# A change to a kernel

A Trainium2 kernel in raw Bass. Each change is traced through the code before it is run; then its result is given, and at the end why.

## The inputs

From the reference program:

~~~python
D_MODEL = 1024
BATCH = 1
SEQ = 1024
DEPTH = 1
A_HEADS = 4
A_HEAD_DIM = 64
A_WIDTH = A_HEADS * A_HEAD_DIM
A_DECAY_LORA = 64
A_ICL_LORA = 64
A_GATE_LORA = 128
A_LN_EPS = 64e-5
B_HEADS = 4
B_HEAD_DIM = 64
B_WIDTH = B_HEADS * B_HEAD_DIM
B_CONV = 4
B_CHUNK = 128
C_Q_HEADS = 8
C_KV_HEADS = 2
C_HEAD_DIM = 64
C_WIDTH = C_Q_HEADS * C_HEAD_DIM
C_KV_WIDTH = C_KV_HEADS * C_HEAD_DIM
WINDOW = 128
C_BLOCK = 128
N_BRANCH = 3
N_GROUPS = 4
EXPERTS_PER_GROUP = 8
N_EXPERTS = N_GROUPS * EXPERTS_PER_GROUP
TOP_K = 2
D_EXPERT = 512
MOE_BLOCK = 128
EPS = 1e-6
ADA_GATE_INIT = 0.5
A_SIZES = (A_WIDTH, A_WIDTH, A_WIDTH, A_DECAY_LORA, A_ICL_LORA, A_GATE_LORA)
A_SHIFT_WIDTH = sum(A_SIZES)
REST_SIZES = (B_WIDTH, B_WIDTH, B_WIDTH, B_WIDTH, B_HEADS, B_HEADS,
              C_WIDTH, C_KV_WIDTH, C_KV_WIDTH, N_BRANCH * D_MODEL)
N_IN = A_SHIFT_WIDTH + sum(REST_SIZES)
kernel_name = 'hybrid_rwkv7_mlstm_swa_hmoe_block'
~~~

The reference program's inputs, by name, type and shape:

~~~text
x: float32 [1, 1024, 1024]
c: float32 [1, 1024]
w_ada: float32 [1, 1024, 6144]
b_ada: float32 [1, 6144]
norm1_g: float32 [1, 1024]
norm2_g: float32 [1, 1024]
w_in: float32 [1, 1024, 5896]
mu_a: float32 [1, 1024]
w0_a: float32 [1, 256]
w2_a: float32 [1, 64, 256]
a0_a: float32 [1, 256]
a2_a: float32 [1, 64, 256]
g2_a: float32 [1, 128, 256]
kk_a: float32 [1, 256]
ka_a: float32 [1, 256]
rk_a: float32 [1, 4, 64]
lnx_g_a: float32 [1, 256]
lnx_b_a: float32 [1, 256]
conv_w_b: float32 [1, 4, 512]
conv_b_b: float32 [1, 512]
bi_b: float32 [1, 4]
bf_b: float32 [1, 4]
hn_g_b: float32 [1, 4, 64]
qn_g_c: float32 [1, 64]
kn_g_c: float32 [1, 64]
sink_c: float32 [1, 8]
w_br_a: float32 [1, 256, 1024]
w_br_b: float32 [1, 256, 1024]
w_br_c: float32 [1, 512, 1024]
w_out: float32 [1, 1024, 1024]
w_rg: float32 [1, 1024, 4]
b_rg: float32 [1, 4]
w_re: float32 [1, 1024, 32]
b_re: float32 [1, 32]
w_e_in: float32 [1, 32, 1024, 1024]
w_e_out: float32 [1, 32, 512, 1024]
~~~

## The kernel

This version passes the check below. Parts that the changes do not touch are left out, as marked.

~~~python
import concourse.bass as bass
from concourse import mybir
from contextlib import ExitStack
T, D = 1024, 1024
P = 128
NT, KT = T // P, D // P
H, N = 4, 64
CH = 8
NG, NE, TOPK, DE = 4, 32, 2, 512
CAP = 96
NX = (T * TOPK - 1) // CAP
NB = NE + NX
NBP = 56
QT = 32
EPS, A_EPS = 1e-6, 64e-5
KAPPA = 0.6065306597126334
BIG = 1e30
def hybrid_block(nc, I, out, dram):
# ... lines 19 to 25 stand in the diff
        PS = [ctx.enter_context(nc.psum_tensor(f"bank{i}", [P, 512], f32))[:, :] for i in range(8)]
        sems = {}
        def sem(name):
            if name not in sems:
                sems[name] = ctx.enter_context(nc.semaphore(name))
            return sems[name]
        def view(off, *dims):
            n = 1
            for d in dims:
                n *= d
            v = SB[:, off:off + n]
            if len(dims) == 2:
                v = v.rearrange("p (a b) -> p a b", a=dims[0])
            if len(dims) == 3:
                v = v.rearrange("p (a b c) -> p a b c", a=dims[0], b=dims[1])
            return v
# ... lines 42 to 46 left out
        TABLE, COUNTS, EXTRAS, X_TABLE = range(NT + 1, NT + 5)
# ... lines 48 to 64 left out
        KC = view(36864, 9 * P)
        VC = view(38016, 9, 2, 65)
        TMP0 = 39296
        CS = view(TMP0, 2, 9, 129)
        KK = view(TMP0 + 2322, 2, T)
        BA = view(TMP0 + 4370, 2, T)
        TMP1 = TMP0 + 6418
        RAW = [view(TMP1, 1028), view(TMP1 + 1028, 1028)]
        at = [TMP1 + 2056]
        def small(*dims):
# ... lines 75 to 77 left out
            v = view(at[0], *dims)
            at[0] += n
# ... lines 80 to 85 stand in the diff
        blk1 = small(P)
# ... lines 87 to 92 stand in the diff
        wr = small(KT, 36)
        br = small(36)
# ... lines 95 to 103 left out
        vrow = view(TMP0 + 1024, P)
# ... lines 105 to 209 left out
        r_lg = view(TMP0 + 4370, NT, 36)
        r0_ = [TMP0 + 4370 + 288]
        def rtmp(*dims):
            n = 1
            for d in dims:
                n *= d
            v = view(r0_[0], *dims)
            r0_[0] += n
            assert r0_[0] <= TMP1 + 1056
            return v
        r_gmx, r_gsum, r_l1, r_l2, r_te, r_w1, r_w2 = (rtmp(NT) for _ in range(7))
        r_gx, r_gv, r_gm, r_ga = rtmp(NG), rtmp(1), rtmp(NG), rtmp(NT, NG)
        r_v, r_rank = rtmp(NT, TOPK), rtmp(NT, TOPK)
        r_m, r_em, r_t = rtmp(NT, TOPK, NE), rtmp(NE), rtmp(TOPK, NE)
        r_mem, r_pre = rtmp(2, NE), rtmp(NT, NE)
# ... lines 225 to 231 stand in the diff
        def rank_bank(t):
# ... lines 233 to 239 stand in the diff
        WE = [[view(12288 * s + 4096 * j, 4, 1024) for j in range(3)] for s in range(2)]
        WX = [view(32768, 4, 1024), view(24576, 4, 1024), view(28672, 4, 1024)]
# ... lines 242 to 253 stand in the diff
            return nc.tensor.matmul(o, l, r, start=start, stop=stop)
        V, A, G, E = nc.vector, nc.scalar, nc.gpsimd, nc.tensor
        TT, TS, STT = V.tensor_tensor, V.tensor_scalar, V.scalar_tensor_tensor
# ... lines 257 to 261 left out
        w_brc = I["w_br_c"][0].rearrange("(a i q) n -> a q i n", a=2, q=N)
        x_t = I["x"][0].rearrange("(t p) n -> t p n", p=P)
# ... lines 264 to 270 stand in the diff
                ap = ap[0] if ap.shape[0] == 1 else ap.rearrange("a b -> (a b)")
            return ap.rearrange("(k p) -> k p", p=P)
# ... lines 273 to 277 left out
        for k, name in enumerate(("qn_g_c", "kn_g_c")):
# ... lines 279 to 290 left out
        slot_target = []
        for r in range(4):
# ... lines 293 to 299 stand in the diff
            (lnxg, I["lnx_g_a"].to_broadcast([P, 256])), (lnxb, I["lnx_b_a"].to_broadcast([P, 256])),
            (hng, I["hn_g_b"].rearrange("a h n -> a (h n)").to_broadcast([P, 256])),
# ... lines 302 to 304 left out
            (br[:, 0:4], I["b_rg"].to_broadcast([P, 4])), (br[:, 4:36], I["b_re"].to_broadcast([P, 32])),
            (sinkr, I["sink_c"].to_broadcast([P, CH])),
# ... lines 307 to 309 left out
        def _(sp):
# ... lines 311 to 321 left out
            def weights(r):
                if r == 1:
                    sp.wait_ge(sem("ada_sum"), 4)
                if r >= 2:
                    sp.wait_ge(sem("proj"), (8, 18)[r - 2])
# ... lines 327 to 343 left out
            def columns(dst, o, c):
                sp.dma_start(dst, w_in[:, :, ds(o + P * c, P)]).then_inc(sem("fill_w"), 16)
            def fill_columns(f):
                sp.dma_start(FWS[f % 2], w_in[:, :, ds((0, OFF_G)[f // NT] + P * (f % NT), P)]).then_inc(s_fill[f % 2], 16)
            def first_gate(c):
                sp.wait_ge(sem("ga_out"), 2 * c)
                sp.dma_start(ga_d[ds(c - 1, 1)].rearrange("o p n -> (o p) n"), ga_o).then_inc(sem("part_st"), 16)
            sp.wait_ge(sem("proj"), 26)
            fill_columns(0)
            fill_columns(1)
            sp.wait_ge(sem("proj"), 34)
# ... lines 355 to 361 left out
            sp.dma_start(FW, w_in[:, :, ds(OFF_G + 2 * D, P)]).then_inc(sem("small_in"), 16)
            first_gate(NT - 1)
            def weights_c(c, first=False):
                if not first:
                    columns(FW, OFF_G + 2 * D, c)
                for a in range(2):
                    sp.dma_start(FWC[64 * a:64 * a + 64], w_brc[a, :, :, ds(P * c, P)]).then_inc(sem("fill_w"), 16)
            def weights_b(c):
                sp.dma_start(FWB, w_in[:, :, ds(OFF_G + D + P * c, P)]).then_inc(sem("fill_wb"), 16)
                sp.dma_start(FBB, w_brb[:, :, ds(P * c, P)]).then_inc(sem("fill_wb"), 16)
# ... lines 372 to 384 left out
            for i in range(4):
                sp.dma_start(HT[:, 2 * i:2 * i + 2], ga_d[2 * i:2 * i + 2].rearrange("c p n -> p c n")).then_inc(m_in[i][0], 16)
# ... lines 387 to 389 left out
            sp.dma_start(gt1, gates_d[0:1, :].to_broadcast([P, D])).then_inc(sem("gate_in"), 16)
            sp.dma_start(gtb, I["b_ada"][:, 2 * D:3 * D].to_broadcast([P, D])).then_inc(sem("gate_in"), 16)
            for dst, src in ((gt2, gates_d[1:2, :]), (gt2b, I["b_ada"][:, 5 * D:6 * D])):
                sp.dma_start(dst[0:CAP, :], src[:, 0:768].to_broadcast([CAP, 768])).then_inc(sem("gate_in"), 16)
                for t in range(3):
                    sp.dma_start(dst[CAP:P, ts(t, 256)], src[:, 768:D].to_broadcast([QT, 256])).then_inc(sem("gate_in"), 16)
            def w_in_half(e, s, j):
                sp.dma_start(WE[s][j], I["w_e_in"][0, ds(e, 1), 512 * j:512 * j + 512, :]
                             .rearrange("a (p k) n -> p (a k) n", p=P)).then_inc(sem(f"win{s}{j}_in"), 16)
            def w_out_of(e, s):
                sp.dma_start(WE[s][2], I["w_e_out"][0, ds(e, 1)]
                             .rearrange("a (p k) n -> p (a k) n", p=P)).then_inc(sem(f"wout{s}_in"), 16)
# ... lines 402 to 417 left out
            for n, v in enumerate((sh2, sc2)):
                sp.dma_start(mods_d[n].rearrange("(k p) -> p k", p=P), v, allow_slow_non_contiguous=True).then_inc(sem("gate_in"), 16)
# ... lines 420 to 430 left out
            sp.wait_ge(sem("xs0_in"), 16)
# ... lines 432 to 459 left out
            sp.wait_ge(sem("router_dve"), EXTRAS)
            n_extra = sp.value_load(i_ex[0:1, NX:NX + 1], min_val=0, max_val=NX)
            sp.wait_ge(sem("y"), 2 * NE)
            with sp.If(n_extra > 0):
                with sp.Fori(0, NX) as j:
                    with sp.If(n_extra > j):
                        e = sp.value_load(i_ex[0:1, ds(j, 1)], min_val=0, max_val=NE - 1)
                        sp.wait_ge(sem("extra_go"), j + 1)
                        for k in range(2):
                            sp.dma_start(WE[0][k], I["w_e_in"][0, ds(e, 1), 512 * k:512 * k + 512, :]
                                         .rearrange("a (p k) n -> p (a k) n", p=P)).then_inc(sem("extra_w"), 16)
                        sp.dma_start(WE[0][2], I["w_e_out"][0, ds(e, 1)]
                                     .rearrange("a (p k) n -> p (a k) n", p=P)).then_inc(sem("extra_w"), 16)
                    with sp.Else():
# ... lines 474 to 479 stand in the diff
            def link(ins):
                chain[0] += 1
                ins.then_inc(sem("pool_step"), 1)
                pool.wait_ge(sem("pool_step"), chain[0])
# ... lines 484 to 521 left out
            link(G.memset(KC[:, 0:P], 0.0))
# ... lines 523 to 526 left out
            link(G.iota(i_tok, pattern=[[P, NT]], base=0, channel_multiplier=1))
            G.memset(eps24, 1e-24).then_inc(sem("setup_pool"), 1)
            pool.wait_ge(s_slot[0], slot_target[0])
            for i in range(4):
# ... lines 531 to 540 stand in the diff
                    pool.wait_ge(sem("b_num"), c)
                    pool.wait_ge(sem("b_wv"), c)
                G.tensor_copy(b_q, QK[:, 0:2, ts(c, P)])
                G.tensor_copy(b_v[:, :, 0:64], VO[:, ds(c, 1), 0:256].rearrange("p o (h n) -> p (o h) n", h=H))\
# ... lines 545 to 549 left out
            def attn(c, first=False):
                if not first:
                    pool.wait_ge(sem("c_scores"), c)
                G.tensor_copy(c_k, KC[:, ds(P * c, 2 * P)])
                G.tensor_copy(c_q, QC[:, :, ts(c, P)]).then_inc(sem("mix_staged"), 1)
            attn(0, True)
            with pool.Fori(1, NT) as c:
                attn(c)
            for c in range(NT):
                pool.wait_ge(sem("b_exp"), c + 1)
                G.tensor_tensor(b_e, b_e, U.unsqueeze(1).to_broadcast([P, H, P]), ALU.mult).then_inc(sem("b_masked"), 1)
                if c < NT - 1:
                    staged(c + 1)
            def by_tile(v):
# ... lines 564 to 570 stand in the diff
                    pool.wait_ge(sem("a_tr"), c)
                    pool.wait_ge(sem("a_lo"), 12 * c)
                G.tensor_copy(a_v, PA[:, 4:6, ts(c, P)]).then_inc(sem("mix_staged"), 1)
            def tmix(c, first=False):
# ... lines 575 to 581 left out
                for q in range(6):
                    for b in halves:
                        G.tensor_tensor(a_lo[q][b], a_sm[b, :, 0, b], lvl[b, q, b].unsqueeze(1).to_broadcast([N, H, N]),
# ... lines 585 to 615 left out
            for rows in e_xs:
                link(G.memset(rows, 0.0))
            pool.wait_ge(sem("router_dve"), TABLE)
            pool.wait_ge(sem("xn_st0"), 16 * NT // 2)
            pool.wait_ge(sem("xn_st1"), 16 * NT // 2)
            def gather(e, s, wait):
                if wait:
                    G.tensor_copy(i_ix[s], i_tab[:, ds(e, 1)]).then_inc(sem("ix_set"), 1)
                    pool.wait_ge(sem("ix_set"), e - 1)
                    pool.wait_ge(sem("xs_used"), e - 1)
                pool.sem_inc(sem("gather_go"), 1)
                pool.indirect_dma_start(out=e_xs[s][0:CAP], out_offset=None, in_=xn_d,
                                        in_offset=bass.IndirectOffsetOnAxis(ap=(i_ix[s] if wait else i_tab[:, e:e + 1])[0:CAP], axis=0),
                                        bounds_check=T - 1, oob_is_err=False)\
# ... lines 630 to 639 stand in the diff
            with pool.If(n_extra > 0):
                pool.wait_ge(sem("router_dve"), X_TABLE)
# ... lines 642 to 647 stand in the diff
                        pool.indirect_dma_start(out=e_xs[1][0:CAP], out_offset=None, in_=xn_d,
# ... lines 649 to 669 stand in the diff
            pe.wait_ge(sem("vecs_in"), 16 * len(vec_rows))
# ... lines 671 to 728 left out
            def group(width, operands, ready=None):
# ... lines 730 to 737 left out
                ins.then_inc(sem("proj"), 1)
# ... lines 739 to 975 left out
            def tmix(c, first=False):
# ... lines 977 to 1031 left out
                for h in range(H):
                    a, p = h % 2, h // 2
                    rows = slice(64 * a, 64 * a + 64)
                    mm(PS[3][rows, ts(p, P)], a_WU[:, h, 0:N], a_sm[:, h, 1, :])
                    ins = mm(PS[4][rows, ts(p, N)], a_WU[:, h, 0:N], a_tok[:, 0, ts(h, N)])
                for h in range(H):
                    a, p = h % 2, h // 2
                    rows = slice(64 * a, 64 * a + 64)
# ... lines 1040 to 1096 left out
            def ranks(t):
                pe.wait_ge(sem("router_dve"), t + 1)
# ... lines 1099 to 1104 left out
                mm(o, ones, r_pre[:, t], False, True).then_inc(sem("r_rank"), 1)
# ... lines 1106 to 1138 left out
            mm(PS[5][:, 0:NE], ones, r_pre[:, NT - 1], False, True).then_inc(sem("r_rank"), 1)
            table(NT - 1)
            pe.wait_ge(sem("router_dve"), COUNTS)
# ... lines 1142 to 1164 left out
            def step(e, s, w, turn):
                pe.wait_ge(sem(f"win{w}0_in"), 16 * turn + 16)
# ... lines 1167 to 1169 left out
                pe.wait_ge(sem(f"win{w}1_in"), 16 * turn + 16)
                first(s, WE[w], 1).then_inc(sem("win_used"), 1)
            def close(e, w, turn, hT=e_hT):
                pe.wait_ge(sem("e_hT"), e + 1)
                pe.wait_ge(sem(f"wout{w}_in"), 16 * turn + 16)
                pe.wait_ge(sem("y_out"), 2 * e)
                second(WE[w], hT)
            pe.wait_ge(sem("xs0_in"), 16)
# ... lines 1178 to 1196 left out
            pe.wait_ge(sem("y_out"), 4)
# ... lines 1198 to 1205 left out
            pe.wait_ge(sem("router_dve"), EXTRAS)
            n_extra = pe.value_load(i_ex[0:1, NX:NX + 1], min_val=0, max_val=NX)
            with pe.If(n_extra > 0):
# ... lines 1209 to 1213 left out
                pe.wait_ge(sem("router_dve"), X_TABLE)
                with pe.Fori(0, NX) as j:
                    with pe.If(n_extra > j):
# ... lines 1217 to 1225 left out
                        pe.wait_ge(sem("y_out"), 2 * (NE + j))
# ... lines 1227 to 1232 left out
        def _(act):
            chain = [0]
            def link(ins):
                chain[0] += 1
                ins.then_inc(sem("act_step"), 1)
                act.wait_ge(sem("act_step"), chain[0])
# ... lines 1239 to 1250 left out
            A.activation(ss[:, 0:4], ss[:, 0:4], ACT.Sqrt, scale=1.0 / D, bias=EPS).then_inc(sem("x_ss"), 1)
            act.wait_ge(sem("setup_dve"), VECS)
            link(A.activation(cond, cond, ACT.Silu))
            A.activation(condb, cond.unsqueeze(2).to_broadcast([P, 8, 32]), ACT.Copy).then_inc(sem("setup_act"), 1)
# ... lines 1255 to 1257 left out
            A.activation(ss[:, 4:8], ss[:, 4:8], ACT.Sqrt, scale=1.0 / D, bias=EPS).then_inc(sem("x_ss"), 1)
# ... lines 1259 to 1275 left out
            def bank():
                act.wait_ge(sem("proj"), g[0] + 1)
# ... lines 1278 to 1297 left out
            def row(n):
# ... lines 1299 to 1305 left out
                act.dma_start(gates_d[n // 2:n // 2 + 1, ts(n % 2, 512)], rowb[0:1, :]).then_inc(sem("row_out"), 16)
# ... lines 1307 to 1352 left out
            def filled(c, half):
# ... lines 1354 to 1356 left out
                A.activation(RAW[0][:, ds(3 + 512 * half, 512)], (PS[1], PS[7])[half], ACT.Copy).then_inc(sem("pa_out"), 1)
# ... lines 1358 to 1443 left out
            def y_out(c):
                act.wait_ge(sem("mix_yT"), 2 * NT + c + 1)
                A.activation(PA[:, 0:2, ts(c, P)], PS[0][:, 0:256].rearrange("p (a n) -> p a n", a=2), ACT.Copy)\
                    .then_inc(sem("mix_done"), 1)
# ... lines 1448 to 1485 left out
            for t in range(NT):
# ... lines 1487 to 1491 left out
                A.activation(ss[:, t:t + 1], ss[:, t:t + 1], ACT.Sqrt, scale=1.0 / D, bias=EPS).then_inc(sem("o_ss"), 1)
# ... lines 1493 to 1502 left out
            act.wait_ge(sem("router_dve"), TABLE)
            def xT_out(e, s, ks=KT):
                act.wait_ge(sem("xs_used"), e + 1)
                for k in range(ks):
                    ins = A.activation(e_xT[s][:, k, :], PS[k // 4][:, ts(k % 4, CAP)], ACT.Identity,
# ... lines 1508 to 1514 left out
            def silu(e, first=False):
                act.wait_ge(sem("win_used"), e + 1)
                if not first:
                    act.wait_ge(sem("e_act"), e)
# ... lines 1519 to 1571 stand in the diff
            with act.Else():
                act.nop()
            act.sem_inc(sem("extra_end"), 1)
            for t in range(NT):
                act.wait_ge(sem("f_sum"), t + 1)
# ... lines 1577 to 1579 left out
        def _(dve):
            chain = [0]
            dsem = sem("dve_step")
            def link(ins):
                chain[0] += 1
                ins.then_inc(dsem, 1)
                dve.wait_ge(dsem, chain[0])
# ... lines 1587 to 1602 left out
            def norms(n):
                dve.wait_ge(sem("x_ss"), n + 1)
                link(V.reciprocal(rstd[:, 4 * n:4 * n + 4], ss[:, 4 * n:4 * n + 4]))
                for t in range(4 * n, 4 * n + 4):
                    TS(XB[t], XB[t], rstd[:, t:t + 1], None, ALU.mult).then_inc(sem("x_norm"), 1)
# ... lines 1608 to 1635 left out
            for half in range(2):
                for k in K_DVE:
                    h = HT[:, k, ts(half, 512)]
                    TS(h, h, sc1[:, k:k + 1], sh1[:, k:k + 1], ALU.mult, ALU.add).then_inc(sem("xT_v"), 1)
# ... lines 1640 to 1670 left out
            STT(g48(g_ax), gif[:, :, 4:8], -1.0, gif[:, :, 4:8], ALU.mult, ALU.max).then_inc(sem("gates_dve"), 1)
            dve.wait_ge(sem("gates_act"), G_LN)
            STT(g48(g_lf), gif[:, :, 4:8], 0.0, g48(g_t), ALU.min, ALU.subtract).then_inc(sem("gates_dve"), 1)
# ... lines 1674 to 1681 left out
            TS(g_D[0:32, :], ident[0:32, 0:32], g_cm[0:32, 127:128], None, ALU.mult).then_inc(sem("gates_dve"), 1)
# ... lines 1683 to 1695 left out
            TS(g_mr[0:32, :], g_cm[0:32, :], g_mc[0:32, 0:1], None, ALU.max).then_inc(sem("gates_dve"), 1)
# ... lines 1697 to 1703 left out
            def weighted(c):
                dve.wait_ge(sem("mix_staged"), NT + c + 1 if c else 1)
                TT(b_wv, b_v, bc(g_w[:, ts(c, 4)], 65), ALU.mult).then_inc(sem("b_wv"), 1)
# ... lines 1707 to 1721 left out
            def attn_scaled(c):
                for n in range(2):
# ... lines 1724 to 1727 left out
                    TT(c_sc[:, heads, :], c_sc[:, heads, :], bc(c_sum[:, heads], 2 * P), ALU.mult).then_inc(sem("c_scaled"), 1)
            def attn(c):
# ... lines 1730 to 1736 left out
                STT(PA[:, c], PA[:, c], mu[:, c:c + 1], RAW[0][:, 3:3 + T], ALU.mult, ALU.add).then_inc(sem("a_shift"), 1)
# ... lines 1738 to 1744 left out
            def middles(c):
# ... lines 1746 to 1749 left out
                TT(a_sgt, a_sgt, CS[:, :, ds(c + 1, 1), 64].rearrange("p a o -> p (a o)"), ALU.add).then_inc(sem("a_nb"), 1)
# ... lines 1751 to 1761 left out
            def keyed(q):
# ... lines 1763 to 1769 left out
                TS(KK[:, p, hs], PA[:, 2 + p, hs], kkc[:, p:p + 1], None, ALU.mult).then_inc(sem("a_kk"), 1)
# ... lines 1771 to 1779 left out
            def mlstm(c):
# ... lines 1781 to 1804 left out
                for h in range(H):
                    a, p = h % 2, h // 2
                    rows = slice(64 * a, 64 * a + 64)
# ... lines 1808 to 1823 left out
                lk(TT(b_hh, b_h[:, :, 0:64], bc(b_rd, 64), ALU.mult))
                lk(TT(b_sq, b_hh, b_hh, ALU.mult))
                lk(V.tensor_reduce(out=b_ms, in_=b_sq, axis=AX, op=ALU.add))
                TS(b_ms, b_ms, 1.0 / N, EPS, ALU.mult, ALU.add).then_inc(sem("root_asked"), 1)
# ... lines 1828 to 1831 left out
                lk(TT(b_hh, b_hh, bc(b_ms, 64), ALU.mult))
                lk(TT(b_hh, b_hh, hng.rearrange("p (h n) -> p h n", h=H), ALU.mult))
                TT(b_hh, b_hh, VO[:, ds(c, 1), 256:512].rearrange("p o (h n) -> p (o h) n", h=H), ALU.mult).then_inc(sem("mix_y"), 1)
                if 1 <= c <= 4:
                    dve.wait_ge(sem("a_ss"), c)
# ... lines 1837 to 1843 stand in the diff
                dve.wait_ge(sem("fill"), F_A + 8 * c + 2 * n + 2)
# ... lines 1845 to 1851 left out
            def tmix(c, first=False):
# ... lines 1853 to 1856 left out
                idb = id64.unsqueeze(1).to_broadcast([P, H, N])
# ... lines 1858 to 1912 left out
                for h in range(H):
                    a, p = h % 2, h // 2
                    rows = slice(64 * a, 64 * a + 64)
# ... lines 1916 to 1939 left out
            TT(r_lg, wr, bc(sh2, 36), ALU.mult).then_inc(sem("setup_dve"), 1)
            dve.wait_ge(sem("setup_dve"), WR_SHIFT)
            TT(wr, wr, bc(sc2, 36), ALU.mult).then_inc(sem("setup_dve"), 1)
# ... lines 1943 to 1954 left out
            def router(t):
# ... lines 1956 to 1960 left out
                STT(r_lg[:, t, :], PS[6][:, 0:36], rstd[:, t:t + 1], br, ALU.mult, ALU.add).then_inc(sem("r_lg"), 1)
            def route(t):
# ... lines 1963 to 1969 left out
                for a, l in enumerate((r_l1, r_l2)):
                    v = r_v[:, t, a:a + 1]
                    link(V.tensor_reduce(out=l[:, t:t + 1], in_=r_em, axis=AX, op=ALU.max))
                    link(STT(r_t[:, 0], r_em, l[:, t:t + 1], r_io, ALU.is_ge, ALU.mult))
                    link(V.tensor_reduce(out=v, in_=r_t[:, 0], axis=AX, op=ALU.max))
                    link(TS(r_m[:, t, a], r_io, v, None, ALU.is_equal))
                    if a == 0:
                        link(STT(r_em, r_m[:, t, 0], -2 * BIG, r_em, ALU.mult, ALU.add))
                if t >= 2:
                    dve.wait_ge(sem("r_rank"), t - 1)
                TT(r_mem[:, t % 2], r_m[:, t, 0], r_m[:, t, 1], ALU.add).then_inc(sem("router_dve"), 1)
                if t < NT - 1:
                    dve.wait_ge(sem("router_dve"), t + 1)
                    link(TT(r_pre[:, t + 1], r_pre[:, t], r_mem[:, t % 2], ALU.add))
            def place(t):
                dve.wait_ge(sem("r_rank"), t + 1)
                if t >= 2:
# ... lines 1987 to 1999 stand in the diff
                    route(t - 1)
# ... lines 2001 to 2013 left out
                TS(o_n[t % 2].rearrange("p (j k q) -> p j k q", j=2, k=4), o_x[t % 2].rearrange("p (j q k) -> p j k q", j=2, k=4),
# ... lines 2015 to 2017 left out
            router(NT - 1)
# ... lines 2019 to 2025 stand in the diff
            TT(r_te, r_l2, r_l1, ALU.subtract).then_inc(sem("r_arg"), 1)
            dve.wait_ge(sem("r_exp"), 2)
            link(V.tensor_reduce(out=r_gsum, in_=r_ga, axis=AX, op=ALU.add))
            link(TS(r_w2, r_te, 1.0, None, ALU.add))
# ... lines 2030 to 2033 left out
            def blocks_known():
                dve.wait_ge(sem("router_dve"), COUNTS)
                link(TS(r_nx, r_cnt, float(CAP), None, ALU.is_gt))
                for m in range(2, (T - 1) // CAP + 1):
                    link(STT(r_nx, r_cnt, float(CAP * m), r_nx, ALU.is_gt, ALU.add))
                link(V.tensor_tensor_scan(out=r_cum, data0=ones[:, 0:NE], data1=r_nx, initial=0.0, op0=ALU.mult, op1=ALU.add))
                link(TT(r_ov, r_cum, r_nx, ALU.subtract))
                link(TT(r_ov, r_ov, r_io, ALU.add))
                link(TS(r_ov, r_ov, -1.0, None, ALU.add))
                link(TT(x_m, r_m, r_ov.unsqueeze(1).unsqueeze(1).to_broadcast([P, NT, TOPK, NE]), ALU.mult))
                link(V.tensor_reduce(out=r_over, in_=x_m, axis=AX, op=ALU.add))
                link(TS(r_own, r_v, -1.0, float(NE), ALU.mult, ALU.add))
                link(TS(r_div, r_rank, float(CAP), None, ALU.is_ge))
                link(TT(r_over, r_over, r_div, ALU.mult))
                for m in range(2, (T - 1) // CAP + 1):
                    link(STT(r_div, r_rank, float(CAP * m), r_div, ALU.is_ge, ALU.add))
# ... lines 2050 to 2058 stand in the diff
                link(V.tensor_reduce(out=r_exs[:, 0:NX], in_=r_ex, axis=AX, op=ALU.add))
                link(TS(r_exs[:, 0:NX], r_exs[:, 0:NX], float(NE - 1), None, ALU.min))
                link(V.tensor_copy(r_exs[:, NX:NX + 1], r_cum[:, NE - 1:NE]))
                V.tensor_copy(i_ex, r_exs).then_inc(sem("router_dve"), 1)
            def blocks_table():
                TS(r_own, r_own, float(-NE), None, ALU.add).then_inc(sem("x_step"), 1)
                dve.wait_ge(sem("x_step"), 1)
                for a, (hot, into) in enumerate(((x_hot, x_in), (x_hot2, x_in2))):
# ... lines 2067 to 2076 stand in the diff
                    dve.wait_ge(sem("e_hT"), e)
                for r in range(3):
                    ins = TT(e_h[:, r, :], e_g[:, r, :], E_GU[r][:, P:2 * P], ALU.mult)
                ins.then_inc(sem("e_act"), 1)
            def y_out(e, s, wait):
                for u in range(2):
                    dve.wait_ge(sem("y"), 2 * e + u + 1)
# ... lines 2084 to 2090 stand in the diff
                    dve.wait_ge(sem("win_used"), used)
                for t in range(3):
                    rows = e_xs[s][ts(t, QT), :].rearrange("p (k b n) -> p k b n", b=4, n=QT)
                    for b in range(4):
                        ins = V.transpose(e_xT[s][ts(b, QT), :, ts(t, QT)], rows[:, :, b, :])
                ins.then_inc(sem("xs_used"), 1)
            def turn_h(e, again=True, hT=e_hT):
# ... lines 2098 to 2100 left out
                for t in range(3):
                    for q in range(4):
                        r, c = (q, t) if q < 3 else (t, 3)
                        ins = V.transpose(hT[ts(q, QT), :, ts(t, QT)],
                                          e_h[ts(c, QT), r, :].rearrange("p (n k) -> p k n", k=4))
# ... lines 2106 to 2108 left out
            for k in range(4, KT):
                ins = TS(e_xT[0][:, k, :], PS[1][:, ts(k - 4, CAP)], sc2e[:, k:k + 1], sh2e[:, k:k + 1], ALU.mult, ALU.add)
# ... lines 2111 to 2116 left out
            y_out(0, 0, None)
            turn_h(1)
            turn_x(3, 1, 1, 2)
            activate(2)
            y_out(1, 1, None)
# ... lines 2122 to 2138 stand in the diff
                pair(i)
            blocks_known()
# ... lines 2141 to 2152 stand in the diff
                blocks_table()
                with dve.Fori(0, NX) as j:
                    with dve.If(n_extra > j):
# ... lines 2156 to 2158 left out
                        y_out(NE + j, 0, None)
                    with dve.Else():
                        dve.nop()
            with dve.Else():
# ... lines 2163 to 2170 stand in the diff
    import numpy as np
    import concourse.bacc as bacc
# ... lines 2173 to 2177 left out
        arrays[f"in_{name}"] = a
        I[name] = nc.dram_tensor(f"in_{name}", a.shape, mybir.dt.from_np(a.dtype), kind="ExternalInput").ap()
# ... lines 2180 to 2186 stand in the diff
    r = run_bass_kernel_spmd(nc, [arrays], core_ids=[0])
    return r.results[0]["out_0"]
~~~

## The check

Each version is built for the chip and then run in the instruction-level simulator with its race detector on. The run must end, and the outputs must be finite and agree with the reference within bounds. A version can fail by a data race, a semaphore race, a deadlock, NaN or inf, wrong values, a read of memory that it has not written, or a refusal by the build. The simulator fills memory that was never written with NaN and refuses most reads of bytes that still belong to an earlier tile.

## Change 1, to the kernel above

~~~diff
--- before.py
+++ after.py
@@ -19,7 +19,7 @@
     f32, i32 = mybir.dt.float32, mybir.dt.int32
     ALU, ACT, AX = mybir.AluOpType, mybir.ActivationFunctionType, mybir.AxisListType.X
     ds, ts = bass.ds, bass.ts
-    x1_d, xn_d, yslot_d, gates_d, ga_d, mods_d = dram
+    x1_d, xn_d, ytok_d, gates_d, ga_d, mods_d = dram
     ctx = ExitStack()
     with ctx:
         SB = ctx.enter_context(nc.sbuf_tensor("arena", [P, 52992], f32))[:, :]
@@ -80,6 +80,7 @@
             assert at[0] <= 52992, at[0]
             return v
         ident, ones = small(P), small(P)
+        e_y1 = view(at[0], D)
         msk = small(4, P)
         sU, U = msk[:, 0, :], msk[:, 1, :]
         dist = small(2, 2 * P)
@@ -87,6 +88,7 @@
         hd2 = small(2)
         id64 = small(N)
         lvl = small(7, P)
+        e_hTl = view(at[0], 4, CAP)
         lnxg, lnxb, hng = small(256), small(256), small(256)
         w2a2 = small(256)
         g2s = small(256)
@@ -225,7 +227,7 @@
         x_m = view(r0_[0], NT, TOPK, NE)
         r_hot, r_in = rtmp(2, TOPK, P), rtmp(2, TOPK, NE)
         r_cnt, r_nx, r_cum, r_ov, r_io = (rtmp(NE) for _ in range(5))
-        r_i4, r_iP, r_tok = rtmp(NG), rtmp(P), rtmp(NT)
+        r_i4, r_iP, r_tok = rtmp(NG), rtmp(P), rtmp(NT, TOPK)
         r_own, r_over, r_div = (rtmp(NT, TOPK) for _ in range(3))
         r_ex, r_exs = rtmp(NX, NE), rtmp(NX + 1)
         x_hot, x_in = view(29184, NT, P), view(30208, NT, NX)
@@ -233,7 +235,8 @@
             return PS[6][:, 64:64 + NE] if t < NT - 2 else PS[4 * (t - NT + 2)][:, 0:NE]
         x_hot2, x_in2 = view(30720, NT, P), view(31744, NT, NX)
         sb_i = ctx.enter_context(nc.sbuf_tensor("ints", [P, 160], i32))[:, :]
-        i_tok, i_s1, i_s2 = (sb_i[:, 8 * k:8 * k + 8] for k in range(3))
+        i_tok, i_dst, i_dstx = sb_i[:, 0:8], sb_i[:, 8:8 + NE], sb_i[:, 122:122 + NX]
+        i_dx = [sb_i[:, 144 + k:145 + k] for k in range(3)]
         i_tab = sb_i[:, 40:40 + NBP]
         i_ex = sb_i[:, 100:100 + NX + 1]
         i_ix = [sb_i[:, 152:153], sb_i[:, 153:154], sb_i[:, 154:155]]
@@ -242,12 +245,11 @@
         e_xs = [view(TMP0 + 2322 + D * s, D) for s in range(2)]
         e_xT = [view(TMP0 + KT * CAP * s, KT, CAP) for s in range(2)]
         e_h, e_hT, e_g = view(36864, 3, P), view(37248, 4, CAP), view(37632, 3, P)
-        e_hTl = view(38784, 4, CAP)
-        e_y = [view(38016, 768), view(TMP0 + 1536, 768)]
+        e_y = [view(38016, D), e_y1]
         E_GU = [PS[3], PS[4], PS[7]]
         gt2, gt2b = view(TMP1 + 1056, 768), view(38912, 768)
         f_x = [view(12288 + 1024 * t, D) for t in range(NT)]
-        f_y = [[view(2048 * i, D), view(2048 * i + 1024, D)] for i in range(4)]
+        f_y = [view(2048 * t if t < 6 else 20480 + 2048 * (t - 6), TOPK, D) for t in range(NT)]
         def bc(ap, n):
             return ap.unsqueeze(2).to_broadcast([ap.shape[0], ap.shape[1], n])
         def mm(o, l, r, start=True, stop=True):
@@ -264,7 +266,7 @@
         out_t = out[0].rearrange("(t p) n -> t p n", p=P)
         x1_t = x1_d.rearrange("(t p) n -> t p n", p=P)
         xn_t = xn_d.rearrange("(t p) n -> t p n", p=P)
-        ys_b = yslot_d.rearrange("(b p) n -> b p n", p=CAP)
+        y_t = ytok_d.rearrange("(a t p) n -> t p a n", a=TOPK, p=P)
         OFF_QK, OFF_VO, OFF_IF, OFF_QC, OFF_KC, OFF_G = 1024, 1536, 2048, 2056, 2568, 2824
         def as_rows(ap):
             while len(ap.shape) > 1:
@@ -293,7 +295,7 @@
             slot_count[r % 2] += 16 * len(slot_loads(r))
             slot_target.append(slot_count[r % 2])
         s_slot = [sem("weights_slot0"), sem("weights_slot1")]
-        fy_in = [(sem("fy_in0"), 0), (sem("fy_in1"), 0), (sem("xs0_in"), 16 * (NE // 2)), (sem("xs1_in"), 16 * (NE // 2))]
+        fy_in = [(sem("fy_in0"), 0), (sem("fy_in1"), 0), (sem("rows_in2"), 16), (sem("rows_in3"), 16)]
         m_in = [(sem("wide_in0"), 80), (sem("wide_in1"), 80), (s_slot[0], slot_target[2]), (s_slot[1], slot_target[3])]
         smalls = [
             (bif[:, 0:4], I["bi_b"].to_broadcast([P, 4])), (bif[:, 4:8], I["bf_b"].to_broadcast([P, 4])),
@@ -474,6 +476,13 @@
                         sp.nop()
             with sp.Else():
                 sp.nop()
+            sp.wait_ge(sem("extra_end"), 1)
+            for a in range(2):
+                sp.wait_ge(sem(f"y_st{a}"), 16 * NE // 2)
+            for t in range(NT):
+                if t >= 4:
+                    sp.wait_ge(fy_in[t % 4][0], fy_in[t % 4][1] + 16)
+                sp.dma_start(f_y[t], y_t[t]).then_inc(fy_in[t % 4][0], 16)
         @block.gpsimd
         def _(pool):
             chain = [0]
@@ -531,10 +540,6 @@
                 G.tensor_copy(RING[0][:, :, ts(i, P)].rearrange("p k (a n) -> p k a n", a=2),
                               QW.rearrange("p k (a i n) -> p k a i n", a=2, i=4)[:, :, :, i])\
                     .then_inc(sem("setup_pool"), 1)
-            pool.wait_ge(sem("proj"), 8)
-            for b in range(NE, NB):
-                pool.dma_start(ys_b[b].rearrange("p (a n) -> p a n", a=8), KC[0:CAP, 0:P].unsqueeze(1).to_broadcast([CAP, 8, P]))\
-                    .then_inc(sem("slots_zero"), 16)
             pool.wait_ge(sem("c_normed"), 5)
             def staged(c):
                 if c:
@@ -564,7 +569,6 @@
                 return v.rearrange("p (t n) -> p t n", n=P)
             def add_to(dst, v):
                 return G.tensor_tensor(dst, dst, by_tile(v), ALU.add)
-            pool.wait_ge(sem("slots_zero"), 16 * NX)
             pool.wait_ge(sem("b_k"), NT)
             def staged(c):
                 if c:
@@ -630,10 +634,38 @@
                     .then_inc(sem(f"xs{s}_in"), 16)
             gather(0, 0, False)
             gather(1, 1, False)
-            with pool.Fori(1, NE // 2) as i:
-                for s in range(2):
-                    pool.wait_ge(sem(f"xs{s}_in"), 16 * i)
-                    gather(2 * i + s, s, True)
+            def scatter(y, ix, stored):
+                pool.sem_inc(sem("gather_go"), 1)
+                pool.indirect_dma_start(out=ytok_d, out_offset=bass.IndirectOffsetOnAxis(ap=ix[0:CAP], axis=0), in_=y[0:CAP, :],
+                                        in_offset=None, bounds_check=TOPK * T - 1, oob_is_err=False).then_inc(stored, 16)
+            def scatter_of(e, s, stored):
+                if stored is not None:
+                    pool.wait_ge(sem(f"y_st{s}"), stored)
+                G.tensor_copy(i_dx[s], i_dst[:, ds(e, 1)]).then_inc(sem("dx_set"), 1)
+                pool.wait_ge(sem("dx_set"), e + 1)
+                pool.wait_ge(sem("y_out"), 2 * e + 2)
+                scatter(e_y[s], i_dx[s], sem(f"y_st{s}"))
+            def next_gather(e, s, turn):
+                pool.wait_ge(sem(f"xs{s}_in"), 16 * turn)
+                gather(e, s, True)
+            next_gather(2, 0, 1)
+            next_gather(3, 1, 1)
+            pool.wait_ge(sem("router_dve"), COUNTS)
+            next_gather(4, 0, 2)
+            scatter_of(0, 0, None)
+            next_gather(5, 1, 2)
+            scatter_of(1, 1, None)
+            next_gather(6, 0, 3)
+            with pool.Fori(1, NE // 2 - 3) as i:
+                e = 2 * i
+                scatter_of(e, 0, 16 * i)
+                next_gather(e + 5, 1, i + 2)
+                scatter_of(e + 1, 1, 16 * i)
+                next_gather(e + 6, 0, i + 3)
+            scatter_of(NE - 6, 0, 16 * (NE // 2 - 3))
+            next_gather(NE - 1, 1, NE // 2 - 1)
+            for e in range(NE - 5, NE):
+                scatter_of(e, e % 2, 16 * (e // 2))
             pool.wait_ge(sem("router_dve"), EXTRAS)
             n_extra = pool.value_load(i_ex[0:1, NX:NX + 1], min_val=0, max_val=NX)
             pool.wait_ge(sem("xs_used"), NE)
@@ -642,6 +674,7 @@
                 with pool.Fori(0, NX) as j:
                     with pool.If(n_extra > j):
                         pool.wait_ge(sem("extra_go"), j + 1)
+                        G.tensor_copy(i_dx[2], i_dstx[:, ds(j, 1)])
                         G.tensor_copy(i_ix[2], i_tab[:, ds(NE + j, 1)]).then_inc(sem("ix_set"), 1)
                         pool.wait_ge(sem("ix_set"), NE - 1 + j)
                         pool.sem_inc(sem("gather_go"), 1)
@@ -649,21 +682,13 @@
                                                 in_offset=bass.IndirectOffsetOnAxis(ap=i_ix[2][0:CAP], axis=0),
                                                 bounds_check=T - 1, oob_is_err=False)\
                             .then_inc(sem("extra_xs"), 16)
+                        pool.wait_ge(sem("y_out"), 2 * (NE + j) + 2)
+                        scatter(e_y[0], i_dx[2], sem("y_stx"))
+                        pool.wait_ge(sem("y_stx"), 16 * j + 16)
                     with pool.Else():
                         pool.nop()
             with pool.Else():
                 pool.nop()
-            pool.wait_ge(sem("slots_zero"), 16 * NX)
-            pool.wait_ge(sem("extra_end"), 1)
-            for s in range(2):
-                pool.wait_ge(sem(f"y_st{s}"), 32 * NE // 2)
-            for t in range(NT):
-                if t >= 4:
-                    pool.wait_ge(sem("f_sum"), t - 3)
-                for k, ix in enumerate((i_s1, i_s2)):
-                    pool.indirect_dma_start(out=f_y[t % 4][k], out_offset=None, in_=yslot_d,
-                                            in_offset=bass.IndirectOffsetOnAxis(ap=ix[:, t:t + 1], axis=0))\
-                        .then_inc(fy_in[t % 4][0], 16)
         @block.tensor
         def _(pe):
             pe.wait_ge(sem("setup_pool"), IDENT)
@@ -1519,53 +1544,36 @@
                 for r in range(3):
                     ins = A.activation(e_g[:, r, :], E_GU[r][:, 0:P], ACT.Silu)
                 ins.then_inc(sem("e_silu"), 1)
-            def store_rows(b, y, stored):
-                rows = ys_b[ds(b, 1)].rearrange("o p n -> (o p) n")
-                act.dma_start(rows[0:CAP, 0:768], y[0:CAP, :]).then_inc(stored, 16)
-                act.dma_start(rows[0:CAP, 768:D].rearrange("(t p) n -> p t n", p=QT),
-                              y[CAP:P, :].rearrange("p (t n) -> p t n", t=3)).then_inc(stored, 16)
-            def store(e, s):
-                act.wait_ge(sem("y_out"), 2 * e + 2)
-                store_rows(e, e_y[s], sem(f"y_st{s}"))
             act.wait_ge(sem("gate_in"), 160 + 64)
             xT_out(0, 0, 4)
             modulate(1, 1)
             silu(0, True)
             silu(1)
             modulate(2, 0)
-            store(0, 0)
             silu(2)
             modulate(3, 1)
-            store(1, 1)
             silu(3)
             modulate(4, 0)
-            store(2, 0)
             with act.Fori(2, NE // 2) as i:
                 e = 2 * i
                 silu(e)
                 modulate(e + 1, 1)
-                store(e - 1, 1)
                 silu(e + 1)
                 with act.If(i < NE // 2 - 1):
                     modulate(e + 2, 0)
                 with act.Else():
                     act.nop()
-                store(e, 0)
             act.wait_ge(sem("router_dve"), EXTRAS)
             n_extra = act.value_load(i_ex[0:1, NX:NX + 1], min_val=0, max_val=NX)
-            act.wait_ge(sem("slots_zero"), 16 * NX)
-            store(NE - 1, 1)
             with act.If(n_extra > 0):
                 for s in range(2):
-                    act.wait_ge(sem(f"y_st{s}"), 32 * NE // 2)
+                    act.wait_ge(sem(f"y_st{s}"), 16 * NE // 2)
                 act.sem_inc(sem("extra_go"), 1)
                 with act.Fori(0, NX) as j:
                     with act.If(n_extra > j):
                         xT_out(NE + j, 1)
                         silu(NE + j)
-                        act.wait_ge(sem("y_out"), 2 * (NE + j) + 2)
-                        store_rows(NE + j, e_y[0], sem("y_stx"))
-                        act.wait_ge(sem("y_stx"), 32 * j + 32)
+                        act.wait_ge(sem("y_stx"), 16 * j + 16)
                         act.sem_inc(sem("extra_go"), 1)
                     with act.Else():
                         act.nop()
@@ -1837,7 +1845,6 @@
                     TS(k_rn[c - 1], PS[4], 1e-24, None, ALU.max).then_inc(sem("a_kkn"), 1)
             for c in range(NT):
                 mlstm(c)
-            dve.wait_ge(sem("slots_zero"), 16 * NX)
             dve.wait_ge(sem("a_prep"), 1)
             chain0 = chain[0]
             def gated(c, n, first=False):
@@ -1987,13 +1994,14 @@
                     dve.wait_ge(sem("r_tab"), t - 1)
                 rank = rank_bank(t).unsqueeze(1).to_broadcast([P, TOPK, NE])
                 link(TT(r_t, r_m[:, t], rank, ALU.mult))
-                TS(r_in[:, t % 2], r_m[:, t], r_tok[:, t:t + 1], None, ALU.mult)
+                TT(r_in[:, t % 2], r_m[:, t], bc(r_tok[:, t], NE), ALU.mult)
                 link(V.tensor_reduce(out=r_rank[:, t], in_=r_t, axis=AX, op=ALU.add))
                 TT(r_hot[:, t % 2], r_iP.unsqueeze(1).to_broadcast([P, TOPK, P]), bc(r_rank[:, t], P), ALU.is_equal)\
                     .then_inc(sem("r_hot"), 1)
             V.memset(r_pre[:, 0], 0.0)
             dve.wait_ge(sem("setup_pool"), R_IOTAP)
-            link(TS(r_tok, i_tok, float(-T), None, ALU.add))
+            TS(r_tok[:, :, 0], i_tok, float(-2 * T), None, ALU.add)
+            link(TS(r_tok[:, :, 1], i_tok, float(-T), None, ALU.add))
             for t in range(NT):
                 if t:
                     router(t - 1)
@@ -2019,7 +2027,9 @@
             route(NT - 1)
             place(NT - 1)
             dve.wait_ge(sem("r_tab"), NT)
-            TS(i_tab[:, 0:NE], PS[7][:, 0:NE], float(T), None, ALU.add).then_inc(sem("router_dve"), 1)
+            link(TS(r_cum, PS[7][:, 0:NE], float(-T), float(T), ALU.is_lt, ALU.mult))
+            STT(i_tab[:, 0:NE], PS[7][:, 0:NE], float(T), r_cum, ALU.add, ALU.add).then_inc(sem("router_dve"), 1)
+            TS(i_dst, PS[7][:, 0:NE], float(2 * T), None, ALU.add)
             dve.wait_ge(sem("r_rank"), NT + 1)
             V.tensor_copy(r_cnt, PS[5][:, 0:NE]).then_inc(sem("router_dve"), 1)
             TT(r_ga, r_lg[:, :, 0:NG], bc(r_gmx, NG), ALU.subtract).then_inc(sem("r_arg"), 1)
@@ -2050,9 +2060,6 @@
                 link(TT(r_own, r_own, r_over, ALU.add))
                 link(TT(r_own, r_own, r_div, ALU.add))
                 link(STT(r_rank, r_div, -float(CAP), r_rank, ALU.mult, ALU.add))
-                link(STT(r_div, r_own, float(CAP), r_rank, ALU.mult, ALU.add))
-                for a, isl in enumerate((i_s1, i_s2)):
-                    V.tensor_copy(isl, r_div[:, :, a])
                 for j in range(NX):
                     ins = TS(r_ex[:, j, :], r_cum, float(j), None, ALU.is_le)
                 link(ins)
@@ -2067,10 +2074,13 @@
                     TT(hot, r_iP.unsqueeze(1).to_broadcast([P, NT, P]), bc(r_rank[:, :, a], P), ALU.is_equal)
                     TT(into, r_iP[:, 0:NX].unsqueeze(1).to_broadcast([P, NT, NX]), bc(r_own[:, :, a], NX), ALU.is_equal)                        .then_inc(sem("x_step"), 1)
                     dve.wait_ge(sem("x_step"), a + 2)
-                    ins = TT(into, into, bc(r_tok, NX), ALU.mult)
+                    ins = TT(into, into, bc(r_tok[:, :, a], NX), ALU.mult)
                 ins.then_inc(sem("r_hot"), 1)
                 dve.wait_ge(sem("r_tab"), NT + 1)
-                TS(i_tab[:, NE:NBP], PS[7][:, 0:NBP - NE], float(T), None, ALU.add).then_inc(sem("router_dve"), 1)
+                TS(r_cum[:, 0:NX], PS[7][:, 0:NX], float(-T), float(T), ALU.is_lt, ALU.mult).then_inc(sem("x_step"), 1)
+                dve.wait_ge(sem("x_step"), 4)
+                TS(i_dstx, PS[7][:, 0:NX], float(2 * T), None, ALU.add)
+                STT(i_tab[:, NE:NB], PS[7][:, 0:NX], float(T), r_cum[:, 0:NX], ALU.add, ALU.add).then_inc(sem("router_dve"), 1)
             def activate(e, turned=True):
                 dve.wait_ge(sem("e_silu"), e + 1)
                 if turned:
@@ -2084,7 +2094,9 @@
                     if u == 0 and wait is not None:
                         dve.wait_ge(sem(f"y_st{s}"), wait)
                     cols = slice(512 * u, 512 * u + (512, 256)[u])
-                    TT(e_y[s][:, cols], PS[5 + u][:, 0:(512, 256)[u]], gt2[:, cols], ALU.mult).then_inc(sem("y_out"), 1)
+                    for r in ((0, 1), (2,))[u]:
+                        TT(e_y[s][ts(r, QT), 768:D], PS[5 + u][CAP:P, ts(r % 2, 256)], gt2[CAP:P, ts(r, 256)], ALU.mult)
+                    TT(e_y[s][0:CAP, cols], PS[5 + u][0:CAP, 0:(512, 256)[u]], gt2[0:CAP, cols], ALU.mult).then_inc(sem("y_out"), 1)
             def turn_x(e, s, turn, used):
                 dve.wait_ge(sem(f"xs{s}_in"), 16 * turn + 16)
                 if used is not None:
@@ -2122,17 +2134,17 @@
             turn_h(2)
             turn_x(4, 0, 2, 3)
             activate(3)
-            y_out(2, 0, 32)
+            y_out(2, 0, 16)
             turn_h(3)
             turn_x(5, 1, 2, 4)
             def pair(i):
                 e = 2 * i
                 activate(e)
-                y_out(e - 1, 1, 32 * (i - 1))
+                y_out(e - 1, 1, 16 * (i - 1))
                 turn_h(e)
                 turn_x(e + 2, 0, i + 1, e + 1)
                 activate(e + 1)
-                y_out(e, 0, 32 * i)
+                y_out(e, 0, 16 * i)
                 turn_h(e + 1)
                 turn_x(e + 3, 1, i + 1, e + 2)
             with dve.Fori(2, NE // 4) as i:
@@ -2141,12 +2153,12 @@
             with dve.Fori(NE // 4, NE // 2 - 1) as i:
                 pair(i)
             activate(NE - 2)
-            y_out(NE - 3, 1, 32 * (NE // 2 - 2))
+            y_out(NE - 3, 1, 16 * (NE // 2 - 2))
             turn_h(NE - 2)
             activate(NE - 1)
             turn_h(NE - 1, False, e_hTl)
-            y_out(NE - 2, 0, 32 * (NE // 2 - 1))
-            y_out(NE - 1, 1, 32 * (NE // 2 - 1))
+            y_out(NE - 2, 0, 16 * (NE // 2 - 1))
+            y_out(NE - 1, 1, 16 * (NE // 2 - 1))
             dve.wait_ge(sem("router_dve"), EXTRAS)
             n_extra = dve.value_load(i_ex[0:1, NX:NX + 1], min_val=0, max_val=NX)
             with dve.If(n_extra > 0):
@@ -2163,8 +2175,8 @@
                 dve.nop()
             dve.wait_ge(sem("gate_in"), 160 + 64 + 16 * NT)
             for t in range(NT):
-                y0, y1 = f_y[t % 4]
-                dve.wait_ge(fy_in[t % 4][0], fy_in[t % 4][1] + 32 * (t // 4) + 32)
+                y0, y1 = f_y[t][:, 0], f_y[t][:, 1]
+                dve.wait_ge(fy_in[t % 4][0], fy_in[t % 4][1] + 16 * (t // 4) + 16)
                 link(STT(f_x[t], y0, w1[:, t:t + 1], f_x[t], ALU.mult, ALU.add))
                 STT(f_x[t], y1, w2[:, t:t + 1], f_x[t], ALU.mult, ALU.add).then_inc(sem("f_sum"), 1)
 def kernel(**inputs):
@@ -2180,7 +2192,7 @@
     f32, i32 = mybir.dt.float32, mybir.dt.int32
     out = nc.dram_tensor("out_0", (1, T, D), f32, kind="ExternalOutput").ap()
     dram = [nc.dram_tensor(n, s, d, kind="Internal").ap() for n, s, d in (
-        ("x1", (T, D), f32), ("xnorm", (T, D), f32), ("y_slots", (NB * CAP, D), f32),
+        ("x1", (T, D), f32), ("xnorm", (T, D), f32), ("y_rows", (TOPK * T, D), f32),
         ("gate_rows", (2, D), f32),
         ("first_gate", (KT, P, T), f32), ("mods", (2, D), f32))]
     hybrid_block(nc, I, out, dram)
~~~

### Trace

1. The hunks in order.
 - `yslot_d` becomes `ytok_d`, laid out by token and choice.
 - `e_y1` is laid over the arena after `ones`. `e_hTl` is laid after `lvl`.
 - `r_tok` grows from NT to NT×2 words.
 - Integer arena: `i_s1`/`i_s2` go. `i_dst`, `i_dstx` and `i_dx` come.
 - `e_y` widens to D. `f_y` gets eight buffers. `y_t` replaces `ys_b`.
 - `fy_in` entries 2 and 3 move to `rows_in2`/`rows_in3`, base 16.
 - SP gains the eight final loads.
 - Pool loses the zero stores, two `slots_zero` waits and the final gathers. It gains scatters interleaved with gathers.
 - ACT loses its stores; `y_st` targets halve.
 - DVE encodes the choice in the table, drops the slot numbers and realigns the folded columns in `y_out`.
 - The DRAM tensor becomes 2T rows.

2. Does `e_y1` hit live data? `msk` is 4·128 = 512 words and `dist` 2·256 = 512, so 1024 words end exactly before `blk1`. `ident` and `ones` are untouched. The first write is `y_out(1, 1, None)` on DVE, after `dve.wait_ge(sem("r_rank"), NT + 1)`. PE increments that semaphore after its rank matmuls, and matmuls complete in order. The masks' earlier users belong to the mixing phases. No printed later reader appears.

3. `e_hTl` takes 384 words: `lnxg` and half of `lnxb`. These are norm parameters of the mixing phase; the write comes in `turn_h(NE - 1, False, e_hTl)`. No printed use conflicts.

4. `e_y[0]` is 38016..39040 and `gt2b` is 38912..39680, so 128 words overlap. Could `gt2b` still be needed? `e_xT[0]` begins at 39296 and also overlaps `gt2b`. More directly, `y_out(0, 0, None)` reads the finished `gt2` before writing `e_y[0][0:CAP]`, and making that `gt2` reads `gt2b`. The addition's own line is left out, but any valid ordering of `gt2` covers the read. `e_g` ends at 37632+384 = 38016, which touches nothing.

5. Scratch from `TMP0+4370+288`: 56+41+32+512+32+64+64+256 = 1057. Adding 512+128+160 gives 1857, 4+128+16 gives 2005, 48 gives 2053, and 672+22 gives 2747. The limit is 6418+1056−4658 = 2816. It fits.
   Integers: 0..8, 8..40, 40..96, 100..122, 122..143, 144..147, 152..155. All are disjoint.

6. Table values. Choice 0 adds tok−2048 (−2048..−1025), choice 1 adds tok−1024 (−1024..−1), and an empty slot gives 0. `i_dst` = value+2048: tok, tok+1024, or 2048. The last exceeds `bounds_check=TOPK*T-1` and is dropped.
   `i_tab` = value+1024+(value<−1024)·1024: tok, tok, 1024. At value −1024 the strict comparison gives 0, hence token 0, correct. Empty gather rows stay out of bounds as before, and `e_xs` was zeroed, so those rows are finite. The integers are small enough for fp32.
   `bc(r_tok[:, t], NE)` is [P,2,NE], matching `r_m[:, t]`. `bc(r_tok[:, :, a], NX)` is [P,NT,NX], matching `into`.

7. Is `i_dst` read from PS[7] too late? `TS(i_dst, ...)` follows the TABLE increment. PE, after `table(NT - 1)`, waits for COUNTS, carried by the next DVE instruction. ScalarE, released by TABLE, waits for `xs_used` before its first PSUM read. Pool also waits COUNTS before `scatter_of(0, 0, None)`. VectorE is strict FIFO, so the later increment covers the write. Each instruction has at most one PSUM tensor input. `r_cum` is linked before its read.
   In `blocks_table`, `x_step` counts 1, 2, 3, then 4; `dve.wait_ge(sem("x_step"), 4)` agrees. `i_dstx` precedes the X_TABLE increment. NX = 2047//96 = 21, NB = 53, so `i_tab[:, NE:NB]` has 21 columns.

8. Pool order against DVE, first trips. Gather 2 needs `xs0_in` 16, `xs_used` 1. Gather 4 needs `xs_used` 3, from turn_x(2), ahead of `y_out(2, 0, 16)`. Scatter 0 then needs `y_out` 2. Gather 5 needs `xs_used` 4, from turn_x(3), before any `y_st` wait. Scatter 1 needs `y_out` 4. Gather 6 needs `xs_used` 5, from turn_x(4), printed before `y_out(2, 0, 16)`. No cycle.
   Trip i=1: scatter 2 waits `y_st0` 16, `y_out` 6; gather 7 needs `xs_used` 6 from turn_x(5), after y_out(2) and turn_h(3). Scatter 3 needs `y_out` 8, from pair(2), whose wait is `y_st1` 16, scatter 1. Gather 8 needs turn_x(6), also in pair(2), after y_out(3).

9. Middle and last trips. i=6: e=12, gathers 17 and 18. Gather 17 waits `xs1_in` 128, eight odd gathers (1..15). Correct. i=12: e=24, gathers 29 (`xs1_in` 224) and 30 (`xs0_in` 240). Scatter 26 waits `y_st0` 208, the 13 even scatters 0..24. Gather 31 waits `xs_used` 30, turn_x(29) in pair(13), after y_out(26). Scatters 27..31 wait 16·(e//2), ending at 240. DVE's y_out(31) waits `y_st1` 240, scatters 1..29. Finals are 256 each, `16 * NE // 2`.
   `dx_set` reaches e+1 at scatter e. `i_dx[s]` is overwritten only after scatter e−2 completed. `ix_set` is 30 before the extras; the wait for j=0 is 31. Correct.

10. Can two scatters in flight collide? Scatter e may overlap scatter e−1 in time on `ytok_d`. The Trainium skill's DMA page states that nothing orders such DMAs and that duplicates lose data. Every (choice, token) pair has one expert and one rank, so live indices are distinct and filler goes nowhere. The bytes are disjoint. Whether the detector judges by the whole tensor cannot be read here; this remains a risk.

11. `y_out` columns: u=0 moves PS[5][96:128] halves to partitions 0..31 and 32..63, columns 768:1024. u=1 moves PS[6][96:128, 0:256] to 64..95. That equals the removed `(t p) n -> p t n` store. Both inputs start at partition 96 and only one is PSUM. The increment sits on the last TT, so the FIFO covers the pieces.

12. Extras: ACT waits both `y_st` 256 before `extra_go`, so `e_y[0]` is free. Pool scatters at `y_out` 2(NE+j)+2 and waits `y_stx`. ACT waits `y_stx` 16j+16 before the next `extra_go`. `i_dx[2]` is copied before the `i_ix[2]` copy whose increment is awaited; the queue is FIFO. No cycle.

13. Final loads. `f_y` 0..5 fill 0..12288; 6 and 7 fill 20480..24576; `f_x` is 12288..20480. Disjoint. SP waits `extra_end` and both `y_st` 256, so all matmuls on those weights and all scatters, extras included, are over. `y_t[t]` is [P,2,D] with row a·T+128t+p, matching the destination. The t≥4 load waits for the earlier one on its semaphore, and DVE's targets are base+16 and base+32. The counts of `rows_in2`/`rows_in3` stand in left-out lines; base 16 cannot be confirmed.

14. Removed waits: `slots_zero` had guarded only KC's zeros and the removed stores. Pool's next wait is `c_normed`. ACT's dropped `y_out` waits guarded only stores; `silu` keeps `win_used` and `e_act`.

15. Nothing printed yields a fault. The riskiest new access is the scatter pair into `ytok_d`, closed by unique indices from the −2T/−T encoding and by SP's `y_st` waits. Residual doubts are the detector's view of indirect writes and the hidden `rows_in` base. The forecast is a pass.

Verdict before the run: it passes the check (chance of passing: 77 in 100).

### Result

The version passed the check. It also gave the right result on a Trainium2 chip.

## Why change 1 passed

A near version deadlocked:

~~~text
DeadlockException: Deadlock detected!
simulate(): machine quiescent with 17 timeline(s) still parked — deadlock:
  core 0 I-10610: parked on SemWait { wait: SyncWait { sync_type: semaphore, id: 254, ant_name: Some("dve_step"), wait_mode: sem_ge_imm, wait_value: Some(569), wait_reg: None }, receive_overhead_ns: 7 }
  core 0 I-10647: parked on SemWait { wait: SyncWait { sync_type: semaphore, id: 97, ant_name: Some("barrier_Pool_Activation_PE_DVE_SP_release"), wait_mode: sem_ge_imm, wait_value: Some(1), wait_reg: None }, receive_overhead_ns: 12 }
[cut]
~~~

From that version to this one:

~~~diff
--- before.py
+++ after.py
@@ -2078,5 +2078,6 @@
                 ins.then_inc(sem("r_hot"), 1)
                 dve.wait_ge(sem("r_tab"), NT + 1)
-                link(TS(r_cum[:, 0:NX], PS[7][:, 0:NX], float(-T), float(T), ALU.is_lt, ALU.mult))
+                TS(r_cum[:, 0:NX], PS[7][:, 0:NX], float(-T), float(T), ALU.is_lt, ALU.mult).then_inc(sem("x_step"), 1)
+                dve.wait_ge(sem("x_step"), 4)
                 TS(i_dstx, PS[7][:, 0:NX], float(2 * T), None, ALU.add)
                 STT(i_tab[:, NE:NB], PS[7][:, 0:NX], float(T), r_cum[:, 0:NX], ALU.add, ALU.add).then_inc(sem("router_dve"), 1)
~~~

The easiest place to break is the new dependency in `blocks_table`, between the write of `r_cum[:, 0:NX]` and the `STT` that reads it. On DVE, `link` advances `chain[0]` once, while the Python code is traced. It then waits for that count on `dve_step`. But `blocks_table()` is issued under `with dve.If(n_extra > 0)`.

If the branch is skipped, its increment never happens, although `chain[0]` already counts it. The next unconditional wait is then one short. That is likely the first `link(STT(f_x[t], y0, ...))` in the final loop.

The near version used `link` on this line and stopped with an instruction parked on `dve_step`, `wait_value: Some(569)`. Another was parked on the release barrier. The message does not name the source line or `n_extra`. That the tested input left the branch untaken is inferred.

The passing version increments `x_step` and waits for 4. The count is 1 from `r_own`, 2 and 3 from the two `into` writes, and 4 here. Every printed `x_step` wait lies inside `blocks_table`, so skipping them all leaves nothing owed. The rule comes from the code, and the message supports it. The taken branch is not shown by these results.

The trace in hindsight. The forecast was right. Steps 8 and 9 decided most of it, and their counts recompute: gather 17 waits for 128, gather 31 for `xs_used` 30, and scatter 26 for 208.

Step 7 counted `x_step` correctly to 4 ("then 4") but never asked why `link` was avoided inside a conditional block, so the near version's fault went unseen.

The pass settles for the simulator the doubts of steps 10 and 13: how the detector treats overlapping scatters, and the base 16 of `rows_in2`/`rows_in3`. Step 4 rested on the left-out `gt2` addition. Steps 2, 3 and 14 rested partly on left-out readers and waits.

To carry over. When a step is added inside a runtime conditional, check whether its semaphore target comes from a counter advanced while tracing and waited on after the block; a skipped branch leaves such a wait short, while a semaphore used only inside the block owes nothing.
